# A change to a kernel

A Trainium2 kernel in raw Bass. Each change is traced through the code before it is run; then its result is given, and at the end why.

## The inputs

From the reference program:

~~~python
D_MODEL = 1024
BATCH = 1
SEQ = 512
DEPTH = 2
HEAD_DIM = 64
NSA_Q_HEADS = 6
NSA_KV_HEADS = 2
NSA_HPG = NSA_Q_HEADS // NSA_KV_HEADS
NSA_WIDTH = NSA_Q_HEADS * HEAD_DIM
N_BRANCH = 3
NSA_KV_COLS = N_BRANCH * 2 * NSA_KV_HEADS * HEAD_DIM
CMP_BLOCK = 32
CMP_STRIDE = 16
CMP_HIDDEN = 64
SEL_BLOCK = 64
SEL_TOP_N = 16
WINDOW = 512
FORCE_SCORE = 1.0e4
GLA_HEADS = 6
GLA_DK = 32
GLA_DV = 64
GLA_WIDTH = GLA_HEADS * GLA_DV
GLA_GATE_RANK = 16
GLA_GATE_NORM = 16.0
GLA_CHUNK = 64
POOL_WINDOWS = (2, 4, 8, 16)
POOL_GROUPS = 4
POOL_GROUP = 64
POOL_WIDTH = POOL_GROUPS * POOL_GROUP
MIX_WIDTH = NSA_WIDTH + GLA_WIDTH + POOL_WIDTH
SPLIT_SIZES = (NSA_WIDTH, NSA_KV_COLS, NSA_Q_HEADS * N_BRANCH,
               GLA_HEADS * GLA_DK, GLA_HEADS * GLA_DK, GLA_WIDTH, GLA_GATE_RANK, GLA_WIDTH,
               POOL_WIDTH)
P_IN = sum(SPLIT_SIZES)
D_FF = 4 * D_MODEL
ROPE_THETA = 500000.0
ROPE_DIM = HEAD_DIM // 4
Q_BLOCK = 128
SEL_Q_BLOCK = 32
LN_EPS = 1e-5
NA_QC = 16
def setup_inputs(seed=0):
    out = dict(first_inputs(seed))
    for name, value in second_inputs(seed + 1).items():
        if name != "x":
            out[name + "_2"] = value
    return out
def setup_inputs(seed=0):
    import zlib
    import numpy as np
    out = dict(_drawn_inputs(seed))
    spreads = {}
    factors = {'cmp_pos': 8.815,
     'gla_w_gate2': 2.931,
     'gla_b_gate': 8.0,
     'gla_norm_g': 22.282,
     'pool_scale': 25.904,
     'b_sink_2': 8.0}
    for name, (base, spread) in spreads.items():
        noise = np.random.default_rng([zlib.crc32(name.encode()), seed]).standard_normal(out[name].shape)
        drawn = base * np.exp(spread * noise) if base else spread * noise
        out[name] = __import__('jax').numpy.asarray(drawn.astype(out[name].dtype))
    for name, factor in factors.items():
        out[name] = (out[name] * factor).astype(out[name].dtype)
    return out
~~~

## The kernel

This version passes the check below. Parts that the changes do not touch are left out, as marked.

~~~python
from contextlib import ExitStack, contextmanager
import numpy as np
import concourse.bass as bass
from concourse import mybir
F32 = mybir.dt.float32
F32R = mybir.dt.float32r
ALU = mybir.AluOpType
ACT = mybir.ActivationFunctionType
AX = mybir.AxisListType
P = 128
S = 512
D = 1024
DC = D // P
QT = S // P
UNIT = 1024
# ... lines 16 to 18 left out
FF2C = 2816 // P
HD = 64
N_CMP = 31
BIG_NEG = -1.0e30
FLOOR = -1.0e20
Q0, KC, VC, KS, KW, VS, VW, GV, GQ, GQX, GK, GKX, GO, PU = 0, 3, 4, 5, 6, 7, 8, 9, 12, 13, 14, 15, 16, 19
N_PROJ = 21
GLR_ROW, GATE_ROW = 64, 96
SM_W1, SM_POS, SM_W2, SM_G2, SM_PW = 0, 4096, 4160, 4288, 4480
SM_W = 4608
V_LN = 0
V_RMS = 64
V_BG, V_NG, V_PS, V_SINK = 192, 196, 202, 206
V_N = 222
T_COS, T_SIN, T_ICNT, T_RESET, T_CAUS, T_CMP, T_GLA, T_B64, T_ROT = (
    0, 512, 1024, 2048, 2560, 3072, 3200, 3328, 3456)
T_N = 3584
A_COS, A_SIN, A_ROT, A_M0, A_M1 = 0, 512, 1024, 1152, 3200
# ... lines 37 to 46 stand in the diff
    def __init__(self, eng):
        self.eng, self.n, self.loops = eng, {}, []
    def at(self, name, back=0, div=1, mult=1):
        v = (self.n.get(name, 0) // div - back) * mult
        for i, per in self.loops:
            k = per.get(name, 0) // div * mult
            if k:
                v = i * k + v
        return v
# ... lines 56 to 65 left out
    def wait(self, sem, k=1):
        self.tick(sem.name, k)
        self.eng.wait_ge(sem, self.at(sem.name))
# ... lines 69 to 79 left out
def build(nc, stream, x_t, p_t, small, vecs, tab1, tab_a, tab_b, consts, out):
    n_units = stream.shape[0]
    with ExitStack() as ctx:
        place = [16512]
        def at(name, shape, dt=F32, offset=None):
            size = int(np.prod(shape[1:])) * 4
            if offset is None:
                offset = place[0]
                place[0] += (size + 31) // 32 * 32
            return nc.alloc_sbuf_tensor_at(name, shape, dt, offset=offset)
        def sem(name):
            s = ctx.enter_context(nc.semaphore(name))
            return s
        h = at("h", [P, DC, S])
        x_at = place[0]
# ... lines 95 to 102 left out
        sq = [at(f"sq{i}", [P, S]) for i in range(2)]
        tmp = [at(f"tmp{i}", [P, S]) for i in range(2)]
# ... lines 105 to 110 left out
        vec = at("vec", [P, V_N])
        mix_at = place[0]
# ... lines 113 to 115 left out
        proj = at("proj", [P, N_PROJ, S], offset=o); o += N_PROJ * S * 4
        sm = at("sm", [P, SM_W], offset=o); o += SM_W * 4
        tb1 = at("tb1", [P, T_N], offset=o); o += T_N * 4
        vtok = at("vtok", [P, QT, 2, P], offset=o); o += QT * 2 * P * 4
        s1_at = o
        assert s1_at + 1056 * 4 <= mix_at + FF2C * 2 * S * 4, (s1_at - mix_at)
        gt = [at(f"gt{i}", [P, 2, S], offset=a_)
              for i, a_ in enumerate((y_at, s1_at, y_at + 4096))]
        at_gla = at("at_gla", [P, QT, 6, P], offset=y_at)
        st_gla = at("st_gla", [P, 8, 2, HD], offset=y_at + QT * 6 * P * 4)
        pt1 = [at(f"pt1_{i}", [P, 9 * P], offset=y_at + i * 9 * P * 4) for i in range(2)]
# ... lines 127 to 141 stand in the diff
        tba = at("tba", [P, A_N], offset=o); o += A_N * 4
        sca = [at(f"sca{i}", [P, 6 * P], offset=o + i * 6 * P * 4) for i in range(3)]; o += 18 * P * 4
        pta = [at(f"pta{i}", [P, 6 * P], offset=o + i * 6 * P * 4) for i in range(2)]; o += 12 * P * 4
        otok = [at(f"otok{i}", [P, QT, P], offset=o + i * QT * P * 4) for i in range(2)]; o += 2 * QT * P * 4
# ... lines 146 to 151 left out
        scb = [at(f"scb{i}", [P, 3 * P], offset=o + i * 3 * P * 4) for i in range(3)]; o += 9 * P * 4
        ptb = [at(f"ptb{i}", [P, 3 * P], offset=o + i * 3 * P * 4) for i in range(2)]; o += 6 * P * 4
        otokb = [at(f"otokb{i}", [P, QT, P], offset=o + i * QT * P * 4) for i in range(2)]; o += 2 * QT * P * 4
# ... lines 155 to 165 left out
        bank = [ctx.enter_context(nc.psum_tensor(f"bank{i}", [P, S], F32)) for i in range(8)]
# ... lines 167 to 179 left out
        x_hi, x_ready = sem("x_hi"), sem("x_ready")
# ... lines 181 to 186 left out
        rot_done, rope_used, rope_done = sem("rot_done"), sem("rope_used"), sem("rope_done")
        turned, turn_read = sem("turned"), sem("turn_read")
        z_done, gk_act, gk_done = sem("z_done"), sem("gk_act"), sem("gk_done")
        gla_exp, gla_in, gla_kend = sem("gla_exp"), sem("gla_in"), sem("gla_kend")
        ds_done, st_done = sem("ds_done"), sem("st_done")
# ... lines 192 to 201 stand in the diff
        blk_turned = sem("blk_turned")
        blk_act, blk_dve = sem("blk_act"), sem("blk_dve")
        pv_done, o_done, o_read = sem("pv_done"), sem("o_done"), sem("o_read")
        ot_turned, ot_hi, ot_ready = sem("ot_turned"), sem("ot_hi"), sem("ot_ready")
# ... lines 206 to 211 left out
        def jobs_nsa():
            for c in range(3):
                for g in range(2):
                    r = slice(g * HD, g * HD + HD)
                    for t in range(QT):
                        n = (t + 1) * P
                        q = proj[r, Q0 + c, t * P:t * P + P]
                        caus = tb1[:, T_CAUS + (QT - 1 - t) * P:T_CAUS + QT * P]
                        yield dict(kind="nsa", t=t, g=g, head=g * 3 + c, segs=[
                            ([(q, kc_c[r, 0:N_CMP])], tb1[:, T_CMP + t * 32:T_CMP + t * 32 + N_CMP],
                             [vc_c[0:N_CMP, r]], 0),
                            ([(q, proj[r, KS, 0:n])], caus, [vtok[:, k, 0, r] for k in range(t + 1)], 1),
                            ([(q, proj[r, KW, 0:n])], caus, [vtok[:, k, 1, r] for k in range(t + 1)], 2)])
        def jobs_a():
            for g in range(2):
                r = slice(g * HD, g * HD + HD)
                for t in range(QT):
                    ts = slice(t * P, t * P + P)
                    yield dict(kind="a", t=t, g=g, head=g, segs=[
                        ([(aq[r, 0, ts], aq[r, 3, :])], tba[:, A_M0 + t * S:A_M0 + t * S + S],
                         [av[:, k, 0, r] for k in range(QT)], 0),
                        ([(aq[r, 1, ts], aq[r, 4, ts]), (aq[r, 2, ts], aq[r, 5, ts])], tba[:, A_M1:A_M1 + 2 * P],
                         [av[:, t, 1, r], av[:, t, 2, r]], 0)])
        def jobs_b(c4):
            for c in range(4):
                for g in range(2):
                    r = slice(g * HD, g * HD + HD)
                    for t in range(QT):
                        lo, hi = max(t - 1, 0), min(t + 2, QT)
                        yield dict(kind="b", t=t, g=g, head=8 * c4 + 4 * g + c, segs=[
                            ([(bk[r, 2 + c, t * P:t * P + P], bk[r, 0, lo * P:hi * P])],
                             tbb[:, B_M + (lo - t + 1) * P:B_M + (hi - t + 1) * P],
                             [bv[:, k, r] for k in range(lo, hi)], 0)])
# ... lines 245 to 258 left out
        def outs_a(pair):
            view = [ao[:, pair, e, :].rearrange("p (j c r) -> p j c r", c=4, r=4) for e in range(2)]
            return (*view, True)
        def outs_b(c4):
            return [(bo[:, c4 * 4 + k, 0, :], bo[:, c4 * 4 + k, 1, :], False) for k in range(4)]
# ... lines 264 to 270 stand in the diff
            c = Count(sp)
            def load(k, wait=True):
                if wait:
                    sp.wait_ge(split_done, c.at("unit", back=3))
                sp.dma_start(raw[k % 4][:, :], stream[c.at("unit"), :, :]).then_inc(raw_in[k % 4], 16)
# ... lines 276 to 323 left out
            def link(ins):
                ins.then_inc(pool_step, 1)
                c.wait(pool_step)
# ... lines 327 to 389 left out
        def _(pe):
            c = Count(pe)
            def unit(bk_, cols, src, chunks, start, stop, last=True, ready=None, also=None):
# ... lines 393 to 403 left out
                if last:
                    mm.then_inc(unit_done, 1)
# ... lines 406 to 408 left out
            def tile(src, spread=(range(8),), ready=None, also=None):
                t = c.next_tile()
                if c.n[f"used{t}"] > 1:
# ... lines 412 to 418 stand in the diff
                    tile(src, spread, *((ready, also) if k == 0 else ()))
                with c.loop(n // per - 1, unit=per * len(spread), **(TILES4 if per == 4 else TILES2)):
                    for k in range(per):
                        tile(src, spread)
            def read_all():
                for t in range(2):
                    pe.wait_ge(bank_free[t], c.at(f"used{t}"))
                if c.n.get("pairs", 0):
                    pe.wait_ge(ot_ready, c.n["pairs"])
# ... lines 428 to 446 left out
            def rope(ap, rot, waited=False, banks=(2, 3)):
# ... lines 448 to 453 left out
                pe.matmul(bank[banks[c.n.get("rope", 0) % n]][:, :], rot, ap, start=True, stop=True).then_inc(rot_done, 1)
                c.tick("rope")
            def turn(groups, banks=(4, 5)):
                for g in groups:
                    k, n = c.n.get("turn", 0), len(banks)
                    if k >= n:
                        pe.wait_ge(turn_read, c.at("turn", back=n - 1))
                    for i, (dst, src) in enumerate(g):
# ... lines 462 to 471 stand in the diff
                    for si, seg in enumerate(jobs[j]["segs"]):
                        n = c.n.get("scored", 0)
# ... lines 474 to 519 left out
                def turn_out(k):
                    pe.wait_ge(o_read, c.n["o"] // 8 * 2)
                    dst = bank_of_group()
                    for t in range(QT):
                        mm = pe.transpose(dst[:, t * P:t * P + P], ot[k % 2][:, t, :], ident[:, :])
                    mm.then_inc(blk_turned, 1)
                scores(0)
                scores(1)
                if last_turns is not None:
                    last_turns()
                    pe.wait_ge(turn_read, c.n["turn"])
                copied = {0: turns(0)}
                n_jobs = len(jobs)
                for j in range(n_jobs):
                    if j + 2 < n_jobs:
                        scores(j + 2)
                    if j + 1 < n_jobs:
                        copied[j + 1] = turns(j + 1)
# ... lines 538 to 545 stand in the diff
                    r = slice(half * 64, half * 64 + 64)
                    for hh in range(6):
                        gi, q = hh // 4, hh % 4
                        mm = pe.matmul(bank[(2, 3, 6, 7)[half * 2 + gi]][q * 32:q * 32 + 32, n // 2 * HD:n // 2 * HD + HD],
                                       gt[2][r, :, :].rearrange("p a s -> p (a s)")[:, t * 192 + hh * 32:t * 192 + hh * 32 + 32],
                                       gv_t(r, t, hh), start=True, stop=True, skip_group_check=True)
                mm.then_inc(ds_done, 1)
# ... lines 553 to 573 left out
            def prepare(k):
# ... lines 575 to 592 left out
                if 18 <= k:
                    c.wait(go_sq)
                    pe.matmul(bank[6][:, :], tb1[:, T_B64:T_B64 + P], sq[0][:, :], start=True, stop=True).then_inc(go_stat, 1)
                if 17 <= k < 20:
# ... lines 597 to 602 stand in the diff
                    rope(proj[:, ROPED[k], :], tb1[:, T_ROT:T_ROT + P], True, (5,))
                if k in TURNED:
                    ch = TURNED[k]
# ... lines 606 to 609 left out
            def pool_mix():
                for k in range(2):
# ... lines 612 to 637 stand in the diff
                    c.wait(consts_in, 48)
                for k in range(1, N_PROJ):
# ... lines 640 to 650 stand in the diff
                    for k in range(4):
# ... lines 652 to 662 left out
            for layer in range(DEPTH):
                ffn2()
                stat_sq()
                first = dict(ready=x_ready, also=square_sum)
                if layer == 0:
# ... lines 668 to 673 stand in the diff
                                rope(aq[:, k - 1, :], tba[:, A_ROT:A_ROT + P])
# ... lines 675 to 681 stand in the diff
                        if n >= 2:
# ... lines 683 to 686 left out
                else:
# ... lines 688 to 693 stand in the diff
                                rope(bk[:, k - 1, :], tbb[:, B_ROT:B_ROT + P])
                            if k == 2:
                                turn_chunk(bk[:, 1, :], 1)
                        read_all()
                        rope(bk[:, 5, :], tbb[:, B_ROT:B_ROT + P], True)
# ... lines 699 to 705 stand in the diff
                            tile(bo)
# ... lines 707 to 710 left out
                for n in range(2):
                    pe.wait_ge(split_done, c.at("unit") + 1)
# ... lines 713 to 722 left out
        def _(act):
# ... lines 724 to 743 left out
            def link(ins):
                ins.then_inc(act_step, 1)
                c.wait(act_step)
# ... lines 747 to 786 left out
            def square_of(src):
                k = c.n.get("sqs", 0)
                act.wait_ge(acc_done, c.at("acc") + 1)
# ... lines 790 to 796 stand in the diff
                    n, t = c.n.get("job", 0) // 4 % 2, job["t"]
# ... lines 798 to 821 left out
                def pair_out(k):
                    src = tmp[k % 2][:, :]
                    if group():
                        act.wait_ge(blk_turned, c.n["blk_turned"])
                        if c.n.get("pairs", 0):
                            act.wait_ge(ot_ready, c.n["pairs"])
                        act.activation(src, bank[5][:, :], ACT.Copy).then_inc(blk_act, 1)
                        act.wait_ge(blk_act, c.n["blk"] // 2 + c.n["blk"] % 2)
                    else:
                        act.wait_ge(blk_dve, c.n["blk"] // 2)
                    c.tick("pairs")
# ... lines 833 to 838 stand in the diff
                    if j + 1 < n_jobs:
# ... lines 840 to 848 stand in the diff
                w0 = grp[0][3]
                first = 0 if w0 == P else P
                if len(grp) * P > first:
                    ins = act.activation(pt_[:, gi * 512 + first:gi * 512 + len(grp) * P], src[:, first:len(grp) * P], ACT.Copy)
                if first:
                    ins = act.activation(pt_[0:w0, 0:P], src[0:w0, 0:P], ACT.Copy)
                ins.then_inc(done, 1)
# ... lines 856 to 866 left out
            for layer in range(DEPTH):
                def prepare(k):
                    if k in (3, 4):
# ... lines 870 to 874 left out
                        act.activation(gt[0][0:w, i, :], gt[0][0:w, i, :], ACT.Ln, bias=1.0).then_inc(gk_act, 1)
                    if k in (5, 6):
                        i, w = k - 5, (128, 64)[k - 5]
                        c.wait(gk_done)
                        act.activation(gt[2][0:w, i, :], gt[0][0:w, i, :], ACT.Exp, scale=1.0 / 16).then_inc(gla_exp, 1)
                        act.activation(gt[1][0:w, i, :], gt[0][0:w, i, :], ACT.Exp, scale=-1.0 / 16).then_inc(gla_exp, 1)
                    if k in (7, 8):
# ... lines 882 to 887 stand in the diff
                    if 17 <= k < 20:
                        if k > 17:
                            c.wait(go_out)
                        link(act.activation(prod[0][:, :], proj[:, GO + k - 17, :], ACT.Exp, scale=-1.0))
                        link(act.activation(prod[0][:, :], prod[0][:, :], ACT.Ln, bias=1.0))
# ... lines 893 to 922 stand in the diff
                        c.next_tile()
                layer_norm(V_LN + 32 * layer, V_LN + 32 * layer + 8, True)
                def up4(i):
                    for k in range(4):
                        units(1)
                        b = c.next_tile()
                        act.activation(tmp[k % 2][:, :], bank[b][:, :], ACT.Relu).then_inc(relu_done, 1)
# ... lines 930 to 963 left out
            for layer in range(DEPTH):
# ... lines 965 to 970 left out
                if layer == 0:
                    for pair in range(4):
# ... lines 973 to 979 stand in the diff
                            square_of(bank[n % 2 * 2 + j][:, :])
                else:
                    for c4 in range(2):
# ... lines 983 to 989 stand in the diff
                rms_post()
# ... lines 991 to 1009 left out
        def _(dve):
# ... lines 1011 to 1028 left out
            def link(ins):
                ins.then_inc(dve_step, 1)
                c.wait(dve_step)
            def free(ins):
                ins.then_inc(bank_free[c.next_tile()], 1)
            def lo_of(dst, src, hi, done):
                dve.tensor_tensor(dst, src, hi.bitcast(F32), ALU.subtract).then_inc(done, 1)
                c.tick(f"made {done.name}")
# ... lines 1037 to 1094 left out
            def rope(ap, cos, sin, banks=(2, 3)):
                c.wait(rot_done)
                k = c.n.get("rope", 0)
                dve.tensor_tensor(tmp[k % 2][:, :], bank[banks[k % len(banks)]][:, :], sin, ALU.mult).then_inc(rope_used, 1)
                link(dve.tensor_tensor(ap, ap, cos, ALU.mult))
                dve.wait_ge(rope_used, k + 1)
                dve.tensor_tensor(ap, ap, tmp[k % 2][:, :], ALU.add).then_inc(rope_done, 1)
                c.tick("rope")
            def turned_into(dst, src, banks=(4, 5)):
                c.wait(turned)
# ... lines 1105 to 1111 stand in the diff
                    n, t = c.n.get("job", 0) // 4 % 2, job["t"]
                    nsa = job["kind"] == "nsa"
# ... lines 1114 to 1172 left out
                def pair_out(k):
                    src = tmp[k % 2][:, :]
                    if group():
                        dve.wait_ge(blk_turned, c.n["blk_turned"])
                        if c.n.get("pairs", 0):
                            dve.wait_ge(ot_ready, c.n["pairs"])
                        dve.tensor_copy(src, bank[6][:, :]).then_inc(blk_dve, 1)
                        dve.wait_ge(blk_dve, c.n["blk"] // 2)
                    c.tick("pairs")
                    c.wait(ot_hi)
                    hi = outs[k][0].bitcast(F32)
                    dve.tensor_tensor(outs[k][1], in_order(outs[k], src), hi, ALU.subtract).then_inc(ot_ready, 1)
                masks(0)
                masks(1)
                if last_turns is not None:
                    last_turns()
                copies(0)
                n_jobs = len(jobs)
                for j in range(n_jobs):
                    if j + 2 < n_jobs:
                        masks(j + 2)
                    if j + 1 < n_jobs:
# ... lines 1195 to 1203 stand in the diff
                if len(grp) * P > first:
                    ins = dve.tensor_copy(pt_[:, gi * 512 + first:gi * 512 + len(grp) * P], src[:, first:len(grp) * P])
                if first:
                    ins = dve.tensor_copy(pt_[0:w0, 0:P], src[0:w0, 0:P])
                ins.then_inc(done, 1)
            def prepare(layer, k):
# ... lines 1210 to 1238 left out
                if k == 12:
# ... lines 1240 to 1248 left out
                    ins.then_inc(st_done, 1)
                if 13 <= k < 17:
                    c.wait(am_done)
                    for hh in range(6):
                        ins = dve.scalar_tensor_tensor(
# ... lines 1254 to 1259 stand in the diff
                    link(dve.tensor_tensor(prod[0][:, :], prod[0][:, :], proj[:, GO + cc, :], ALU.mult))
# ... lines 1261 to 1263 left out
                    dve.tensor_tensor(proj[:, GO + cc, :], tmp[1][:, :], prod[0][:, :], ALU.mult).then_inc(go_out, 1)
                    c.wait(go_out)
                if 17 <= k < 20:
                    c.wait(go_done)
                    dve.tensor_copy(tmp[0][0:64, :], bank[2][0:64, :])
                    dve.tensor_copy(tmp[0][64:128, :], bank[3][64:128, :]).then_inc(go_copied, 1)
# ... lines 1270 to 1319 stand in the diff
                for j in (1, 5):
# ... lines 1321 to 1326 left out
            for layer in range(DEPTH):
# ... lines 1328 to 1335 stand in the diff
                        b = bank[c.n.get("tile", 0) % 2]
# ... lines 1337 to 1379 left out
            for layer in range(DEPTH):
# ... lines 1381 to 1387 left out
                if layer == 0:
                    for pair in range(4):
                        for k in range(9):
                            units(1)
                            b = bank[c.n["tile"] % 2]
# ... lines 1393 to 1406 stand in the diff
                            c.wait(sq_done)
                            dve.tensor_copy(y[:, 2 * n + j, :], bank[n % 2 * 2 + j][:, :]).then_inc(emb_read, 1)
                else:
# ... lines 1410 to 1415 stand in the diff
                                rope(bk[:, k - 1, :], tbb[:, B_COS:B_COS + S], tbb[:, B_SIN:B_SIN + S])
# ... lines 1417 to 1423 stand in the diff
                residual(g + 24, g + 32)
# ... lines 1425 to 1441 left out
    pos = np.arange(S, dtype=f)
# ... lines 1443 to 1464 left out
    t1 = np.concatenate([cos, sin, icnt, reset, mask(4 * P, 3 * P, lambda d: d <= 0), cmp_, gla, b64, rot], 1)
# ... lines 1466 to 1566 left out
    t1, ta, tb, cs = tables()
# ... lines 1568 to 1581 left out
~~~

## The check

Each version is built for the chip and then run in the instruction-level simulator with its race detector on. The run must end, and the outputs must be finite and agree with the reference within bounds. A version can fail by a data race, a semaphore race, a deadlock, NaN or inf, wrong values, a read of memory that it has not written, or a refusal by the build. The simulator fills memory that was never written with NaN and refuses most reads of bytes that still belong to an earlier tile. The race detector takes semaphore waits and drains, with what follows from them, as order. Queue order serves between TensorE's matmuls and transposes, except in the row-tile case below; on another engine it does not order a compute instruction's write after an earlier compute instruction's read, whatever the distance. It also counts as data races, when nothing orders them, two engines on one PSUM bank and 32-partition quadrant, reads included; two matmuls from different row tiles of one tiling mode into one bank and quadrant; and two Pool instructions in which different Q7 cores both read or both write the same 16 partitions, the cores being counted from each operand's start partition. A wait on an engine's compute instruction covers its earlier compute instructions. Most reads of SBUF or PSUM bytes last written under another tensor's name are refused, padding included.

## Change 1, to the kernel above

~~~diff
--- before.py
+++ after.py
@@ -37,10 +37,10 @@
 A_N = 3456
 B_COS, B_SIN, B_ROT, B_M = 0, 512, 1024, 1152
 B_N = 1536
-ORDER = (GQX, GK, GKX, GQ, KC, GV, GV + 1, GV + 2, KS, KW, Q0, Q0 + 1, Q0 + 2, PU, PU + 1,
-         GO, GO + 1, GO + 2, VS, VW, VC)
-ROPED = {5: KC, 9: KS, 11: Q0, 12: Q0 + 1, 13: Q0 + 2, 14: KW}
-TURNED = {7: GV, 8: GV + 1, 9: GV + 2, 10: GK, 11: GKX, 18: GQX, 19: VS, 20: VW}
+ORDER = (GQX, GK, GKX, GQ, KC, GV, GV + 1, GV + 2, KS, KW, VC, Q0, Q0 + 1, PU, PU + 1,
+         GO, GO + 1, GO + 2, Q0 + 2, VS, VW)
+ROPED = {5: KC, 9: KS, 10: KW, 12: Q0, 13: Q0 + 1, 19: Q0 + 2}
+TURNED = {7: GV, 8: GV + 1, 9: GV + 2, 10: GK, 11: GKX, 18: GQX, 20: VS}
 TILES4 = dict(tile=4, used0=2, used1=2)
 TILES2 = dict(tile=2, used0=1, used1=1)
 class Count:
@@ -127,15 +127,14 @@
         sc1 = [at(f"sc1_{i}", [P, 1056], offset=a_)
                for i, a_ in enumerate((y_at + 18 * P * 4, s1_at, mix_at + GQ * S * 4))]
         win = at("win", [P, S], offset=s1_at + 1056 * 4 + 320)
-        xp = [at(f"xp{i}", [P, 32, 32], offset=x_at + i * 4096) for i in range(2)]
-        kc_c = at("kc_c", [P, 32], offset=x_at + 8192)
-        vc_c = at("vc_c", [32, P], offset=x_at + 8320)
-        hid = at("hid", [P, 2, 32], offset=x_at + 8832)
+        kc_c = at("kc_c", [P, 32], offset=s1_at + 1056 * 4 + 320 + QT * P * 4)
+        vc_c = at("vc_c", [32, P], offset=s1_at + 1056 * 4 + 320 + QT * P * 4 + 128)
+        hid = at("hid", [P, 2, 32], offset=s1_at + 1056 * 4 + 320 + QT * P * 4 + 640)
         gate_c = at("gate_c", [P, QT, 18], offset=s1_at + 1056 * 4)
         cmpb = at("cmpb", [P, 2], offset=s1_at + 1056 * 4 + 288)
         otok1 = [at(f"otok1_{i}", [P, QT, P], offset=a_)
                  for i, a_ in enumerate((s1_at + 1056 * 4 + 320, y_at + 18 * P * 4 + 1056 * 4))]
-        assert s1_at + 1056 * 4 + 320 + QT * P * 4 <= mix_at + FF2C * 2 * S * 4
+        assert s1_at + 1056 * 4 + 320 + QT * P * 4 + 896 <= mix_at + FF2C * 2 * S * 4
         o = mix_at
         aq = at("aq", [P, 9, S], offset=o); o += 9 * S * 4
         av = at("av", [P, QT, 3, P], offset=o); o += QT * 3 * P * 4
@@ -192,10 +191,10 @@
         am_done, am_read = sem("am_done"), sem("am_read")
         go_done, go_copied, go_sq, go_stat = sem("go_done"), sem("go_copied"), sem("go_sq"), sem("go_stat")
         go_rstd, go_silu, go_out = sem("go_rstd"), sem("go_silu"), sem("go_out")
-        mx_hi, mx_ready = sem("mx_hi"), sem("mx_ready")
-        pooled, pool_mm = sem("pooled"), sem("pool_mm")
-        cmp_in, cmp_mm, cmp_bias, cmp_hid, cmp_out, cmp_ready = (
-            sem("cmp_in"), sem("cmp_mm"), sem("cmp_bias"), sem("cmp_hid"), sem("cmp_out"), sem("cmp_ready"))
+        mx_hi = sem("mx_hi")
+        pooled, pool_mm, pool_read = sem("pooled"), sem("pool_mm"), sem("pool_read")
+        cmp_mm, cmp_bias, cmp_hid, cmp_out, cmp_ready = (
+            sem("cmp_mm"), sem("cmp_bias"), sem("cmp_hid"), sem("cmp_out"), sem("cmp_ready"))
         gate_exp, gate_in = sem("gate_exp"), sem("gate_in")
         scored, score_read = sem("scored"), sem("score_read")
         max_ready, exp_done = sem("max_ready"), sem("exp_done")
@@ -264,7 +263,7 @@
         def in_order(out_, src):
             return src.rearrange("p (r c j) -> p j c r", r=4, c=4) if out_[2] else src
         def o_bank(job, head, s):
-            return (7, 0, 1)[s] if job["kind"] == "nsa" else (7, 0)[head % 2]
+            return (7, 0, 1)[s] if job["kind"] == "nsa" else (7, 4)[head % 2]
         block = ctx.enter_context(nc.Block())
         @block.sync
         def _(sp):
@@ -412,7 +411,7 @@
                     pe.wait_ge(bank_free[t], c.at(f"used{t}", back=1))
                 for n, chunks in enumerate(spread):
                     pe.wait_ge(split_done, c.at("unit") + 1)
-                    unit(bank[t], [j * P for j in range(len(chunks))], src, chunks, n == 0, n == len(spread) - 1,
+                    unit(bank[t], [kc % 8 * P for kc in chunks], src, chunks, n == 0, n == len(spread) - 1,
                          ready=ready, also=also)
             def tiles_of(n, per, src, spread=(range(8),), ready=None, also=None):
                 for k in range(per):
@@ -462,10 +461,10 @@
                         mm = pe.transpose(dst(bank[banks[k % n]]), src, ident[:src.shape[0], :src.shape[0]])
                     mm.then_inc(turned, 1)
                     c.tick("turn")
-            def turn_chunk(ap, back):
+            def turn_chunk(ap, back, banks=(4, 5)):
                 b = (c.n["tile"] - 1 - back) % 2
                 pe.wait_ge(bank_free[b], c.at(f"used{b}"))
-                turn([[(lambda b, i=i: b[:, i * P:i * P + P], ap[:, i * P:i * P + P]) for i in range(QT)]])
+                turn([[(lambda b, i=i: b[:, i * P:i * P + P], ap[:, i * P:i * P + P]) for i in range(QT)]], banks)
             def attend(jobs, sc, pt, ot, last_turns=None):
                 jobs = list(jobs)
                 def scores(j):
@@ -538,8 +537,8 @@
                     values(j, copied[j])
                     if pair_done(j):
                         turn_out(j // 8 - 1)
-                turn_out(n_jobs // 8 - 1)
                 c.tick("pairs", n_jobs // 8)
+                return lambda: turn_out(n_jobs // 8 - 1)
             def ds():
                 for n in range(8):
                     t, half = n // 2, n % 2
@@ -597,6 +596,30 @@
                     if k > 17:
                         c.wait(go_copied)
                     gla_out(k - 17)
+                if k in (14, 15):
+                    kind = k - 14
+                    if kind == 0:
+                        pe.wait_ge(rope_used, c.n["rope"])
+                        c.wait(rope_done, 5)
+                    w1 = lambda r, j: sm[r, SM_W1 + kind * 2048 + j * HD:SM_W1 + kind * 2048 + j * HD + HD]
+                    for g in range(2):
+                        r = slice(g * HD, g * HD + HD)
+                        for j in range(32):
+                            src = proj[r, (KC, VC)[kind], j:j + 16 * (N_CMP - 1) + 1:16]
+                            pe.matmul(bank[5][r, kind * 32:kind * 32 + N_CMP], w1(r, j), src, start=j == 0, stop=j == 31, skip_group_check=True)
+                        for j in range(32):
+                            mm = pe.matmul(bank[5][r, kind * 32 + N_CMP:kind * 32 + 32], w1(r, j),
+                                           sm[r, SM_POS + 32 * kind + j:SM_POS + 32 * kind + j + 1], start=j == 0, stop=j == 31, skip_group_check=True)
+                    mm.then_inc(cmp_mm, 1)
+                if k == 18:
+                    c.wait(cmp_hid)
+                    for g in range(2):
+                        r = slice(g * HD, g * HD + HD)
+                        pe.matmul(bank[7][r, 0:N_CMP], sm[r, SM_W2:SM_W2 + HD], hid[r, 0, 0:N_CMP], start=True, stop=True, skip_group_check=True)
+                        mm = pe.matmul(bank[(7, 5)[g]][0:N_CMP, P:P + HD], hid[r, 1, 0:N_CMP], sm[r, SM_W2 + HD:SM_W2 + 2 * HD], start=True, stop=True, skip_group_check=True)
+                    mm.then_inc(cmp_out, 1)
+                if k == 19:
+                    c.wait(cmp_ready)
                 if k in ROPED:
                     if k == 5:
                         c.wait(tab_in, 16)
@@ -612,26 +635,9 @@
                     c.wait(pooled)
                     for e in range(2):
                         r = slice(e * HD, e * HD + HD)
-                        mm = pe.matmul(bank[4 + 2 * k + e][r, :], sm[r, SM_PW + k * HD:SM_PW + k * HD + HD], proj[r, PU + k, :],
+                        mm = pe.matmul(bank[6 + k][r, :], sm[r, SM_PW + k * HD:SM_PW + k * HD + HD], proj[r, PU + k, :],
                                        start=True, stop=True)
                     mm.then_inc(pool_mm, 1)
-            def compress():
-                for kind in range(2):
-                    c.wait(cmp_in)
-                    for g in range(2):
-                        r = slice(g * HD, g * HD + HD)
-                        for j in range(32):
-                            mm = pe.matmul(bank[(2, 0)[kind] + g][r, 0:32], sm[r, SM_W1 + kind * 2048 + j * HD:SM_W1 + kind * 2048 + j * HD + HD],
-                                           xp[kind][r, j, :], start=j == 0, stop=j == 31, skip_group_check=True)
-                    mm.then_inc(cmp_mm, 1)
-                c.wait(cmp_hid, 4)
-                c.wait(mx_hi, 5)
-                for g in range(2):
-                    r = slice(g * HD, g * HD + HD)
-                    pe.matmul(bank[6 + g][r, 0:N_CMP], sm[r, SM_W2:SM_W2 + HD], hid[r, 0, 0:N_CMP], start=True, stop=True, skip_group_check=True)
-                    mm = pe.matmul(bank[4 + g][0:N_CMP, r], hid[r, 1, 0:N_CMP], sm[r, SM_W2 + HD:SM_W2 + 2 * HD], start=True, stop=True, skip_group_check=True)
-                mm.then_inc(cmp_out, 1)
-                c.wait(cmp_ready)
             for layer in range(DEPTH):
                 tile(x, ready=x_ready)
                 if layer == 0:
@@ -640,11 +646,14 @@
                     tile(x)
                     prepare(k)
                 c.wait(go_copied)
-                pe.wait_ge(turn_read, c.n["turn"])
-                read_all()
-                pool_mix()
-                compress()
-                attend(jobs_nsa(), sc1, pt1, otok1)
+                c.wait(rope_done)
+                def last_turns():
+                    turn_chunk(proj[:, VW, :], 0, (4,))
+                    read_all()
+                    c.wait(go_out, 3)
+                    pool_mix()
+                    c.wait(pool_read, 2)
+                attend(jobs_nsa(), sc1, pt1, otok1, last_turns)()
                 c.wait(x_ready, 5)
                 read_all()
                 with c.loop(2, unit=4, **TILES4):
@@ -668,6 +677,8 @@
                     for pair in range(4):
                         for k in range(9):
                             tile(x, **(first if pair == k == 0 else {}))
+                            if pair and k == 0:
+                                out_()
                             if pair == 0 and k == 1:
                                 c.wait(tab_in, 16)
                             if 1 <= k < 7:
@@ -675,7 +686,8 @@
                             if k >= 7:
                                 turn_chunk(aq[:, k - 1, :], 1)
                         c.wait(rope_done, 6)
-                        attend(jobs_a(), sca, pta, otok, lambda: turn_chunk(aq[:, 8, :], 0))
+                        out_ = attend(jobs_a(), sca, pta, otok, lambda: turn_chunk(aq[:, 8, :], 0))
+                    out_()
                     read_all()
                     for n in range(4):
                         pe.wait_ge(split_done, c.at("unit") + 1)
@@ -688,6 +700,8 @@
                     for c4 in range(2):
                         for k in range(6):
                             tile(x, **(first if c4 == k == 0 else {}))
+                            if c4 and k == 0:
+                                out_()
                             if c4 == 0 and k == 1:
                                 c.wait(tab_in, 16)
                             if k in (1, 3, 4, 5):
@@ -699,7 +713,8 @@
                         c.wait(rope_done, 4)
                         c.tick("rope_done")
                         pe.wait_ge(rope_used, c.n["rope"])
-                        attend(jobs_b(c4), scb, ptb, otokb, lambda: pe.wait_ge(rope_done, c.n["rope_done"]))
+                        out_ = attend(jobs_b(c4), scb, ptb, otokb, lambda: pe.wait_ge(rope_done, c.n["rope_done"]))
+                    out_()
                     read_all()
                     with c.loop(2, unit=4, **TILES4):
                         for k in range(4):
@@ -790,7 +805,7 @@
                 act.activation(sq[k % 2][:, :], src, ACT.Square).then_inc(sq_done, 1)
                 c.tick("sqs")
                 c.tick("acc")
-            def attend(jobs, sc, pt, outs):
+            def attend(jobs, sc, pt, outs, last_turns=None, later=None):
                 jobs = list(jobs)
                 def exps(j):
                     job = jobs[j]
@@ -833,6 +848,8 @@
                     act.activation(outs[k][0], in_order(outs[k], src), ACT.Copy).then_inc(ot_hi, 1)
                 exps(0)
                 exps(1)
+                if last_turns is not None:
+                    last_turns()
                 copies(0)
                 n_jobs = len(jobs)
                 for j in range(n_jobs):
@@ -840,9 +857,11 @@
                         copies(j + 1)
                     if j + 2 < n_jobs:
                         exps(j + 2)
+                    if later is not None and j == 2:
+                        later()
                     if pair_done(j):
                         pair_out(j // 8 - 1)
-                pair_out(n_jobs // 8 - 1)
+                return lambda: pair_out(n_jobs // 8 - 1)
             def log_exp():
                 act.preload_act_table_set("natural_log_exp_and_others")
             def copy_group(pt_, gi, grp, src, done):
@@ -882,6 +901,10 @@
                         i, w = k - 7, (128, 64)[k - 7]
                         c.wait(gk_done)
                         act.activation(gt[0][0:w, i, :], gt[0][0:w, i, :], ACT.Exp, scale=1.0 / 16).then_inc(gla_exp, 1)
+                    if k == 16:
+                        c.wait(cmp_bias)
+                        act.activation(hid[:, :, 0:N_CMP], sq[1][:, 64:128].rearrange("p (a n) -> p a n", a=2)[:, :, 0:N_CMP],
+                                       ACT.Exp, scale=-2.0 * 0.7978845608028654).then_inc(gate_exp, 1)
                     if k >= 18:
                         c.wait(go_stat)
                         rstd(bank[6][:, :], 1)
@@ -893,30 +916,25 @@
                         act.activation(prod[0][:, :], prod[0][:, :], ACT.Exp, scale=-1.0).then_inc(go_silu, 1)
                         c.wait(go_copied)
                         act.activation(sq[0][:, :], tmp[0][:, :], ACT.Square).then_inc(go_sq, 1)
+                    if k == 19:
+                        c.wait(cmp_ready)
+                        act.activation(gate_c[:, :, :], gate_c[:, :, :], ACT.Exp, scale=-1.0).then_inc(gate_exp, 1)
+                def scale_pooled():
+                    for k in range(2):
+                        c.wait(pool_mm)
+                        ps = V_PS + 2 * layer + k
+                        act.activation(proj[:, PU + k, :], bank[6 + k][:, :], ACT.Copy, scale=vec[:, ps:ps + 1]).then_inc(pool_read, 1)
+                def mixed_hi():
+                    c.wait(pool_read, 2)
+                    for m, ch in enumerate((GO, GO + 1, GO + 2, PU, PU + 1)):
+                        act.activation(x[:, 3 + m, 0, :], proj[:, ch, :], ACT.Copy).then_inc(mx_hi, 1)
                 for k in range(N_PROJ):
                     units(1)
                     c.next_tile()
                     prepare(k)
                 c.wait(go_out)
-                for cc in range(3):
-                    act.activation(x[:, 3 + cc, 0, :], proj[:, GO + cc, :], ACT.Copy).then_inc(mx_hi, 1)
-                for k in range(2):
-                    c.wait(pool_mm)
-                    ps = V_PS + 2 * layer + k
-                    for e in range(2):
-                        r = slice(e * HD, e * HD + HD)
-                        ins = act.activation(proj[r, PU + k, :], bank[4 + 2 * k + e][r, :], ACT.Copy, scale=vec[r, ps:ps + 1])
-                    link(ins)
-                    act.activation(x[:, 6 + k, 0, :], proj[:, PU + k, :], ACT.Copy).then_inc(mx_hi, 1)
-                for kind in range(2):
-                    for g in range(2):
-                        r = slice(g * HD, g * HD + HD)
-                        c.wait(cmp_bias)
-                        act.activation(hid[r, kind, 0:N_CMP], tmp[0][r, 64:64 + N_CMP], ACT.Exp,
-                                       scale=-2.0 * 0.7978845608028654).then_inc(gate_exp, 1)
-                c.wait(cmp_ready)
-                act.activation(gate_c[:, :, :], gate_c[:, :, :], ACT.Exp, scale=-1.0).then_inc(gate_exp, 1)
-                attend(jobs_nsa(), sc1, pt1, [(x[:, k, 0, :], x[:, k, 1, :], False) for k in range(3)])
+                attend(jobs_nsa(), sc1, pt1, [(x[:, k, 0, :], x[:, k, 1, :], False) for k in range(3)],
+                       scale_pooled, mixed_hi)()
                 with c.loop(2, split=4, unit_done=4, **TILES4):
                     for k in range(4):
                         units(1)
@@ -973,7 +991,10 @@
                         for k in range(9):
                             units(1)
                             c.next_tile()
-                        attend(jobs_a(), sca, pta, [outs_a(pair)])
+                            if pair and k == 0:
+                                out_()
+                        out_ = attend(jobs_a(), sca, pta, [outs_a(pair)])
+                    out_()
                     for n in range(4):
                         units(1)
                         for j in range(2):
@@ -983,7 +1004,10 @@
                         for k in range(6):
                             units(1)
                             c.next_tile()
-                        attend(jobs_b(c4), scb, ptb, outs_b(c4))
+                            if c4 and k == 0:
+                                out_()
+                        out_ = attend(jobs_b(c4), scb, ptb, outs_b(c4))
+                    out_()
                     with c.loop(2, split=4, unit_done=4, sqs=4, acc=4, **TILES4):
                         for k in range(4):
                             tile_square(1)
@@ -1105,7 +1129,7 @@
                 k = c.n.get("turn", 0)
                 dve.tensor_copy(dst, src(bank[banks[k % len(banks)]])).then_inc(turn_read, 1)
                 c.tick("turn")
-            def attend(jobs, sc, pt, ot, outs, last_turns=None):
+            def attend(jobs, sc, pt, ot, outs, last_turns=None, later=None):
                 jobs = list(jobs)
                 def masks(j):
                     job = jobs[j]
@@ -1195,9 +1219,11 @@
                         copies(j + 1)
                     if jobs[j]["t"] == QT - 1:
                         norm(j)
+                    if later is not None and j == 2:
+                        later()
                     if pair_done(j):
                         pair_out(j // 8 - 1)
-                pair_out(n_jobs // 8 - 1)
+                return lambda: pair_out(n_jobs // 8 - 1)
             def copy_group(pt_, gi, grp, src, done):
                 w0 = grp[0][3]
                 first = 0 if w0 == P else P
@@ -1254,6 +1280,26 @@
                             at_gla[:, k - 13, hh, :], bank[(2, 3, 6, 7)[hh % 4]][:, hh // 4 * P:hh // 4 * P + P], 3.0e38,
                             tb1[:, T_GLA:T_GLA + P], ALU.min, ALU.mult)
                     ins.then_inc(am_read, 1)
+                z, u, t = (sq[1][:, i * 64:i * 64 + 64].rearrange("p (a n) -> p a n", a=2) for i in range(3))
+                if k == 16:
+                    c.wait(cmp_mm, 2)
+                    link(dve.tensor_copy(cmpb[:, :], bank[5][:, N_CMP:64:32]))
+                    for kind in range(2):
+                        ins = dve.tensor_scalar(z[:, kind, 0:N_CMP], bank[5][:, kind * 32:kind * 32 + N_CMP],
+                                                cmpb[:, kind:kind + 1], None, ALU.add)
+                    link(ins)
+                    link(dve.tensor_tensor(t[:, :, 0:N_CMP], z[:, :, 0:N_CMP], z[:, :, 0:N_CMP], ALU.mult))
+                    link(dve.tensor_scalar(t[:, :, 0:N_CMP], t[:, :, 0:N_CMP], 0.044715, 1.0, ALU.mult, ALU.add))
+                    dve.tensor_tensor(u[:, :, 0:N_CMP], t[:, :, 0:N_CMP], z[:, :, 0:N_CMP], ALU.mult).then_inc(cmp_bias, 1)
+                if k == 17:
+                    c.wait(gate_exp)
+                    link(dve.tensor_scalar(t[:, :, 0:N_CMP], hid[:, :, 0:N_CMP], 1.0, None, ALU.add))
+                    link(dve.reciprocal(t[:, :, 0:N_CMP], t[:, :, 0:N_CMP]))
+                    dve.tensor_tensor(hid[:, :, 0:N_CMP], t[:, :, 0:N_CMP], z[:, :, 0:N_CMP], ALU.mult).then_inc(cmp_hid, 1)
+                if k == 20:
+                    c.wait(gate_exp)
+                    link(dve.tensor_scalar(gate_c[:, :, :], gate_c[:, :, :], 1.0, None, ALU.add))
+                    link(dve.reciprocal(gate_c[:, :, :], gate_c[:, :, :]))
                 if k >= 18:
                     cc = k - 18
                     c.wait(go_silu)
@@ -1270,50 +1316,22 @@
                 if k in ROPED:
                     rope(proj[:, ROPED[k], :], tb1[:, T_COS:T_COS + S], tb1[:, T_SIN:T_SIN + S], (5,))
                 if k in TURNED:
-                    ch = TURNED[k]
-                    three = lambda b: b[:, :].rearrange("p (t d) -> p t d", t=QT)
-                    kt_ = gt[2][:, :, :].rearrange("p a s -> p (a s)")[:, 0:QT * 192].rearrange("p (t d) -> p t d", t=QT)
-                    turned_into(*{
-                        GK: (kt_[:, :, 0:128], three),
-                        GKX: (kt_[:, :, 128:192], lambda b: b[:, 0:256].rearrange("p (t d) -> p t d", t=QT)),
-                        VS: (vtok[:, :, 0, :], three), VW: (vtok[:, :, 1, :], three),
-                        GQX: (gate_c[:, :, :], lambda b: three(b)[:, :, GATE_ROW:GATE_ROW + 18]),
-                    }.get(ch, (proj[:, ch, :], lambda b: b[:, :])), (4,))
-            def compress():
-                for kind in range(2):
-                    src = proj[:, (KC, VC)[kind], :]
-                    win = bass.AP(tensor=src.tensor, offset=src.offset, ap=[list(src.ap[0]), [1, 32], [16, N_CMP]])
-                    dve.tensor_copy(xp[kind][:, :, 0:N_CMP], win)
-                    pos = sm[:, SM_POS + 32 * kind:SM_POS + 32 * kind + 32]
-                    dve.tensor_copy(xp[kind][:, :, N_CMP:32].rearrange("p j o -> p (j o)"), pos).then_inc(cmp_in, 1)
-                for m, ch in enumerate((GO, GO + 1, GO + 2, PU, PU + 1)):
-                    c.wait(mx_hi)
-                    lo_of(x[:, 3 + m, 1, :], proj[:, ch, :], x[:, 3 + m, 0, :], x_ready)
-                z, t1 = tmp[0], tmp[1]
-                for kind in range(2):
-                    c.wait(cmp_mm)
+                    turned_chunk(TURNED[k])
+                if k == 18:
+                    c.wait(cmp_out)
+                    dve.tensor_copy(kc_c[:, 0:N_CMP], bank[7][:, 0:N_CMP])
                     for g in range(2):
-                        r = slice(g * HD, g * HD + HD)
-                        ps = bank[(2, 0)[kind] + g][r, 0:32]
-                        link(dve.tensor_copy(cmpb[r, 0:1], ps[:, N_CMP:32]))
-                        zz = z[r, 0:N_CMP]
-                        link(dve.tensor_scalar(zz, ps[:, 0:N_CMP], cmpb[r, 0:1], None, ALU.add))
-                        link(dve.tensor_tensor(t1[r, 0:N_CMP], zz, zz, ALU.mult))
-                        link(dve.tensor_scalar(t1[r, 0:N_CMP], t1[r, 0:N_CMP], 0.044715, 1.0, ALU.mult, ALU.add))
-                        dve.tensor_tensor(z[r, 64:64 + N_CMP], t1[r, 0:N_CMP], zz, ALU.mult).then_inc(cmp_bias, 1)
-                        c.wait(gate_exp)
-                        link(dve.tensor_scalar(t1[r, 0:N_CMP], hid[r, kind, 0:N_CMP], 1.0, None, ALU.add))
-                        link(dve.reciprocal(t1[r, 64:64 + N_CMP], t1[r, 0:N_CMP]))
-                        dve.tensor_tensor(hid[r, kind, 0:N_CMP], t1[r, 64:64 + N_CMP], zz, ALU.mult).then_inc(cmp_hid, 1)
-                c.wait(cmp_out)
-                for g in range(2):
-                    r = slice(g * HD, g * HD + HD)
-                    dve.tensor_copy(kc_c[r, 0:N_CMP], bank[6 + g][r, 0:N_CMP])
-                    ins = dve.tensor_copy(vc_c[0:N_CMP, r], bank[4 + g][0:N_CMP, r])
-                ins.then_inc(cmp_ready, 1)
-                c.wait(gate_exp)
-                link(dve.tensor_scalar(gate_c[:, :, :], gate_c[:, :, :], 1.0, None, ALU.add))
-                link(dve.reciprocal(gate_c[:, :, :], gate_c[:, :, :]))
+                        ins = dve.tensor_copy(vc_c[0:N_CMP, g * HD:g * HD + HD], bank[(7, 5)[g]][0:N_CMP, P:P + HD])
+                    ins.then_inc(cmp_ready, 1)
+            def turned_chunk(ch):
+                three = lambda b: b[:, :].rearrange("p (t d) -> p t d", t=QT)
+                kt_ = gt[2][:, :, :].rearrange("p a s -> p (a s)")[:, 0:QT * 192].rearrange("p (t d) -> p t d", t=QT)
+                turned_into(*{
+                    GK: (kt_[:, :, 0:128], three),
+                    GKX: (kt_[:, :, 128:192], lambda b: b[:, 0:256].rearrange("p (t d) -> p t d", t=QT)),
+                    VS: (vtok[:, :, 0, :], three), VW: (vtok[:, :, 1, :], three),
+                    GQX: (gate_c[:, :, :], lambda b: three(b)[:, :, GATE_ROW:GATE_ROW + 18]),
+                }.get(ch, (proj[:, ch, :], lambda b: b[:, :])), (4,))
             c.wait(consts_in, 48)
             dve.tensor_scalar(nsink[:, :], vec[:, V_SINK:V_SINK + 16], -1.0, None, ALU.mult)
             for layer in range(DEPTH):
@@ -1328,8 +1346,12 @@
                 for k in range(N_PROJ):
                     copy_tile(proj[:, ORDER[k], :])
                     prepare(layer, k)
-                compress()
-                attend(jobs_nsa(), sc1, pt1, otok1, [(x[:, k, 0, :], x[:, k, 1, :], False) for k in range(3)])
+                def mixed_lo():
+                    for m, ch in enumerate((GO, GO + 1, GO + 2, PU, PU + 1)):
+                        c.wait(mx_hi)
+                        lo_of(x[:, 3 + m, 1, :], proj[:, ch, :], x[:, 3 + m, 0, :], x_ready)
+                attend(jobs_nsa(), sc1, pt1, otok1, [(x[:, k, 0, :], x[:, k, 1, :], False) for k in range(3)],
+                       lambda: turned_chunk(VW), mixed_lo)()
                 with c.loop(2, hi_done=4, unit_done=4, **TILES4) as i:
                     for k in range(4):
                         units(1)
@@ -1393,14 +1415,17 @@
                             view = [t[:, :].rearrange("p (j c r) -> p r c j", c=4, r=4) for t in (b, rs_in)]
                             free(dve.tensor_tensor(aq[:, k, :].rearrange("p (r c j) -> p r c j", r=4, c=4),
                                                    *view, ALU.mult))
+                            if pair and k == 0:
+                                out_()
                             if pair == 0 and k == 1:
                                 c.wait(tab_in, 16)
                             if 1 <= k < 7:
                                 rope(aq[:, k - 1, :], tba[:, A_COS:A_COS + S], tba[:, A_SIN:A_SIN + S])
                             if k >= 7:
                                 turned_into(av[:, :, k - 7, :], lambda b: b[:, :].rearrange("p (t d) -> p t d", t=QT))
-                        attend(jobs_a(), sca, pta, otok, [outs_a(pair)],
-                               lambda: turned_into(av[:, :, 2, :], lambda b: b[:, :].rearrange("p (t d) -> p t d", t=QT)))
+                        out_ = attend(jobs_a(), sca, pta, otok, [outs_a(pair)],
+                                      lambda: turned_into(av[:, :, 2, :], lambda b: b[:, :].rearrange("p (t d) -> p t d", t=QT)))
+                    out_()
                     for n in range(4):
                         units(1)
                         for j in range(2):
@@ -1410,6 +1435,8 @@
                     for c4 in range(2):
                         for k in range(6):
                             scale_tile(bk[:, k, :])
+                            if c4 and k == 0:
+                                out_()
                             if c4 == 0 and k == 1:
                                 c.wait(tab_in, 16)
                             if k in (1, 3, 4, 5):
@@ -1417,7 +1444,8 @@
                             if k == 2:
                                 turned_into(bv[:, :, :], lambda b: b[:, :].rearrange("p (t d) -> p t d", t=QT))
                         rope(bk[:, 5, :], tbb[:, B_COS:B_COS + S], tbb[:, B_SIN:B_SIN + S])
-                        attend(jobs_b(c4), scb, ptb, otokb, outs_b(c4))
+                        out_ = attend(jobs_b(c4), scb, ptb, otokb, outs_b(c4))
+                    out_()
                     with c.loop(2, hi_done=4, unit_done=4, sq_done=4, **TILES4) as i:
                         for k in range(4):
                             copy_tile_sq(y[:, i * 4 + k, :], 1)
~~~

### Trace

1. The hunks, in order.
   - `ORDER` moves VC to index 10 and Q0+2 to 18. `ROPED` and `TURNED` get new keys.
   - `xp` is dropped; `kc_c`, `vc_c` and `hid` move from x_at to behind `win`.
   - Semaphores: `mx_ready` and `cmp_in` go, `pool_read` comes.
   - `o_bank` becomes (7, 4) for kinds a and b. Weight columns become `kc % 8 * P`.
   - `turn_chunk` takes `banks`. The last `turn_out`/`pair_out` of each `attend` is returned, and for kinds a and b called later.
   - Compression moves into `prepare` at k = 14 to 20: bank 5, bank 7, `sq[1]`, `cmpb`, `hid`.
   - `pool_mix` uses banks 6 and 7, inside `last_turns`. The `x` hi/lo copies go to `later`, at j == 2.

2. Space. If the mix region starts at mix_at, s1_at is 43008+18432+14336+4096 = 79872. The new end is 79872+4224+320+2048+896 = 87360, against 90112. `kc_c` takes 128 bytes, `vc_c` 512, `hid` 256: exactly 896. `otok1_0` and `win` end where `kc_c` starts, so nothing overlaps.

3. Order tables. Indices: KC 4, KS 8, KW 9, VC 10, Q0 11, Q0+1 12, Q0+2 18, VS 19, VW 20. Ropes at 5, 9, 10, 12, 13, 19 each follow their tile by one. VS turns at 20 and VW in `last_turns`. PU (13, 14) and GO (15 to 17) have not moved.

4. PE at k = 14. Five ropes are behind it, so `c.wait(rope_done, 5)` matches. The fifth rope is DVE's k = 13 work, after the copy of VC at k = 10, which also orders VC. `rope_used` frees bank 5. The largest source slice is j = 31: 31 + 480 = 511, in range. In bank 5, g = 0 writes partitions 0-63 from row tile 0 and g = 1 writes 64-127 from row tile 64, so quadrants stay apart. Starting column 31 clears bits only; the finished sums in 0:31 remain, because the Trainium skill's PSUM page says `first_mm` clears bits, not data.

5. DVE at k = 16. `c.wait(cmp_mm, 2)` follows both kinds. Slice `N_CMP:64:32` is columns 31 and 63, the two position sums. z, u, t are `sq[1]` columns 0:64, 64:128, 128:192; each dependent operation is linked. ACT waits `cmp_bias`, reads 64:128 and writes `hid`. DVE at k = 17 waits `gate_exp`, which also orders its overwrite of t. `gate_exp` gets 1 at k = 16 and 1 at k = 19, against waits at 17 and 20.

6. PE at k = 18. `cmp_hid` covers DVE's earlier `am_read` reads of bank 7 and its reads of bank 5. Does bank 7 quadrant 0 see two row tiles? kc for g = 0 and vc for g = 0 both use rows 0-63; vc for g = 1 comes from rows 64-127 but goes to bank 5. No clash there. PE waits `cmp_ready` at k = 19 before the rope into bank 5, and that wait also publishes `kc_c` and `vc_c`.

7. `gate_c`. DVE turns GQX at k = 18 before the `cmp_ready` increment, ACT exponentiates after `cmp_ready`, and DVE finishes at k = 20 after `gate_exp`.

8. Cycles at k = 17 to 20. ACT 17 waits `go_copied` from DVE 17, which needs `gate_exp` from ACT 16. PE 18 needs `go_sq` from ACT 17 and `cmp_hid` from DVE 17. DVE 18 needs `cmp_out` from PE 18. ACT 19 needs `cmp_ready` from DVE 18. DVE 20 needs `gate_exp` from ACT 19. Every edge points backwards.

9. Scratch of the rope at k = 19. It is the first rope inside the GLA output stage, where `tmp[0]` is live. Its index is 5 in the first layer and 11 in the second, so it writes `tmp[1]`, not `tmp[0]`. DVE's last read of `tmp[1]` is closed by `c.wait(go_out)` at k = 19. Whether ACT's `rstd(bank[6][:, :], 1)` at k = 20 also writes `tmp[1]` lies in omitted lines. If it does, nothing printed orders it after the rope: `go_sq` of k = 19 waits only for `go_copied`, which DVE issues before its rope. This stays open.

10. NSA `last_turns`. PE issues scores(0) and scores(1), turns VW in bank 4, then waits `read_all` and `go_out` 3, which follows ACT's `rstd` read of bank 6. DVE's bank 7 reads ended at `cmp_ready`. `pool_mix` writes bank 6+k, one row tile per 64 partitions. ACT waits `pool_mm`, scales and increments `pool_read`; PE waits for 2 before turns(0) and values(0). ACT and DVE reach their parts after two jobs' exps and masks. No cycle shows.
    Score banks are in omitted lines. The earlier code already turned in banks 4 and 5 after scores(0) and scores(1) of kind a, which suggests bank 4 is not a score bank there.

11. `later` at j == 2. ACT overwrites `x` only after exps that followed PE scores, hence after the last projection tile. It waits `pool_read` 2, then makes five `mx_hi`; DVE makes five `x_ready`, matching PE's `c.wait(x_ready, 5)`. GO was published by ACT's third `go_out` wait.

12. Deferred outputs. PE issues tile 0 of the next pair, then `turn_out`; ACT and DVE call `out_()` after the same tile. Tiles use banks 0 and 1, and o now uses 7 and 4, so tile 0 meets no unread output. Could a turn at k = 7 (k = 2 for kind b) overwrite bank 4 or 5 too early? It waits for a `bank_free` that DVE gives after its `out_()`. That contains `c.wait(ot_hi)`, hence ACT's bank 5 read, and DVE's norm reads of bank 4 are earlier still. Rope's `tmp` writes also come after DVE's `out_()`. The last `out_()` runs before `read_all`, which waits `ot_ready` for all pairs.

13. `rope_done` accounting. PE now ticks 6 per NSA layer, equal to the increments. An uncounted or pre-counted amount in omitted lines cannot be judged. The columns `kc % 8` equal the old ones for any run of chunks that starts at a multiple of eight in order; the callers' spreads are partly omitted.

14. Weighing. The printed lines show no certain fault. The riskiest new access is the rope at k = 19 writing `tmp[1]`. On the DVE side `c.wait(go_out)` closes it; towards ACT's `rstd` it rests on unseen lines. The compression chain closes through `cmp_mm`, `cmp_bias`, `gate_exp`, `cmp_hid`, `cmp_out` and `cmp_ready`. The forecast is a pass, with a data race as the main alternative.

Verdict before the run: it passes the check (chance of passing: 66 in 100).

### Result

The version failed with a data race.

~~~text
PsumBankConflict: PSUM bank conflict (core 0): DVE READ(bank4) and the earlier PE WRITE(bank4) both use PSUM bank 4, partitions 0-31, and nothing orders them: the earlier instruction is PE instruction #950 and engine DVE is only synchronized with PE instructions through #947.
Prior Instruction I-1734 :  PE Matmult out=[dt.float32@bank4_set:[[512, 128], [1, 128]]] in=[dt.float32@proj_75_set+3072:[[10752, 64], [1, 128]], dt.float32@proj_75_set:[[10752, 64], [1, 128]]] start_tensor_calc=True stop_tensor_calc=True tile_size=(64, 128) tile_position=(0, 0)  update:S[scored]++1
Current Instruction I-16198 : DVE TensorCopy wait:S[turned]>=7 out=[dt.float32@vtok_78_set:[[1024, 128], [256, 4], [1, 128]]] in=[dt.float32@bank4_set:[[512, 128], [1, 512]]]  update:S[turn_read]++1
  Fil
~~~

## Trying a fix

The write is PE #950, incrementing `scored`: its operands are Q0 and KW of the first NSA job, so it is the window segment of scores(0), in bank 4. The read is DVE's copy at `turned` 7, into `vtok` slot 0: the VS turn of k = 20. DVE is synchronized with PE only through #947; the rest is cut. The change removed `pe.wait_ge(turn_read, c.n["turn"])`, so PE writes scores before that copy has read bank 4. That wait must return. The same slip remains in `last_turns`: the VW turn enters bank 4 after scores(0) and scores(1), while a window segment there is likely unread. Bank 5 suits it: its last rope read precedes `rope_done`, and `attend` waits for `turn_read` before turns(0).

~~~diff
--- before.py
+++ after.py
@@ -648,6 +648,7 @@
                 c.wait(go_copied)
                 c.wait(rope_done)
+                pe.wait_ge(turn_read, c.n["turn"])
                 def last_turns():
-                    turn_chunk(proj[:, VW, :], 0, (4,))
+                    turn_chunk(proj[:, VW, :], 0, (5,))
                     read_all()
                     c.wait(go_out, 3)
@@ -1332,5 +1333,5 @@
                     VS: (vtok[:, :, 0, :], three), VW: (vtok[:, :, 1, :], three),
                     GQX: (gate_c[:, :, :], lambda b: three(b)[:, :, GATE_ROW:GATE_ROW + 18]),
-                }.get(ch, (proj[:, ch, :], lambda b: b[:, :])), (4,))
+                }.get(ch, (proj[:, ch, :], lambda b: b[:, :])), (5,) if ch == VW else (4,))
             c.wait(consts_in, 48)
             dve.tensor_scalar(nsink[:, :], vec[:, V_SINK:V_SINK + 16], -1.0, None, ALU.mult)
~~~

PE now waits for all seven turn reads before it scores, and DVE makes the seventh without needing any score, so no cycle arises. The VW turn and its copy both name bank 5, free since the last rope, and the following `turn_read` wait protects the first block group. No count or space total changes. The risk is a second fault in the parts not yet reached: the pooling mix, the deferred outputs or left-out lines. Chance of passing: 77 in 100.

The patched version failed with a data race.

~~~text
RaceCondition: Single-core race (core 0)
WRITE(tmp0_64) without proper synchronization with prior op READ(tmp0_64) which is DVE instruction #1535, but this WRITE is only synchronized with DVE instructions through #1534.
Prior Instruction I-18829 : DVE TensorTensor wait:S[ot_hi]>=7 out=[dt.float32r@ao_107_set+512:[[4096, 128], [1, 512]]] in=[dt.float32@tmp0_64_set:[[512, 128], [1, 32], [32, 4], [128, 4]], dt.float32@ao_107_set:[[4096, 128], [1, 512]]] op=AluOpType.subtract  update:S[ot_ready]++1
Current Instruction I-18835 : DVE TensorTensor wait:S[rot_done]>=19 out=[dt.float32@tmp0_64_set:[[512, 128], [1, 512]]] in=[dt.float32@bank2_set:[[512, 128], [1, 512]], dt.float32@tba_99_set+512:[[3456, 128], [1, 512]]] op=AluOpType.mult  update:S[rope_used]++1
~~~

### A second try, on top of the first

The bank 4 fault no longer shows; another, hidden behind it, does. DVE's deferred `pair_out` of pair 0, waiting for `ot_hi` 7, reads `tmp[0]` in instruction #1535 to make the low half. The overwrite is the first rope of pair 1: `rot_done` 19 is rope index 6 + 6 + 6 = 18, hence `tmp[0]` again, and DVE is synchronized with itself only through #1534. The line that set it off is the call of `out_()` between tile 0 and the ropes; before, a whole projection restart did not have that read just ahead in this loop body. Queue order does not cover a write after a read on DVE. One repair is for DVE to wait for its own `ot_ready`. Kind b calls `out_()` in the same place, so it gets the wait too.

~~~diff
--- before.py
+++ after.py
@@ -1419,4 +1419,5 @@
                             if pair and k == 0:
                                 out_()
+                                dve.wait_ge(ot_ready, c.n["pairs"])
                             if pair == 0 and k == 1:
                                 c.wait(tab_in, 16)
@@ -1439,4 +1440,5 @@
                             if c4 and k == 0:
                                 out_()
+                                dve.wait_ge(ot_ready, c.n["pairs"])
                             if c4 == 0 and k == 1:
                                 c.wait(tab_in, 16)
~~~

Each `pair_out` on DVE ticks `pairs` once and increments `ot_ready` once, so the waited count is exactly that of the last low-half write, already issued on the same queue: no deadlock. It covers both `tmp` buffers, and `c.wait(ot_hi)` already covers ACT's read. No increment is added. The remaining risk lies in phases not yet reached, namely the kind b outputs and the second layer's compression. Chance of passing: 80 in 100.

The patched version passed the check.

The pass confirms that both races are gone, though the patched version was not run on a chip. The patch cures both by making each overwrite wait for the read before it. PE's scores(0) now follow the VS copy. Moving VW to bank 5 guesses at left-out score banks, and neither it nor the kind b wait was tested alone. "A whole projection restart" explains nothing: the moved `out_()` is what matters. The second try also named the second layer's compression among the phases not yet reached. That was wrong: both NSA layers precede kind a, as its own count of 6 + 6 + 6 ropes shows.

## Why change 1 failed

Both faults follow one rule: a write needs an order after the earlier read of the same bytes or, between engines, of the same bank and quadrant. The check states it, and the Trainium skill's PSUM page states it for banks. DVE's own wait on `turned` orders only the transpose before its read, not PE's next write. `c.wait(rope_done)` reaches DVE only to its rope of k = 19. Before the change the deleted `turn_read` wait gave that order.

The `tmp[0]` race needs the same order within DVE, where queue order does not serve. Before the change the subtract stood ahead of tile 0's copy on DVE. PE's next rope likely waited for that copy's `bank_free`, so `rot_done` carried the order.

On a chip, a TensorE write beside a VectorE read in one bank and quadrant raises `PSUM_COLLISION`, and the scores can replace the transpose before it is copied.

The trace in hindsight. Step 1 did not list the removed waits, and no step visited `pe.wait_ge(turn_read, c.n["turn"])`. Step 10 inferred from kind a that bank 4 "is not a score bank there" and carried this to NSA. The printed code pointed the other way: NSA outputs take `(7, 0, 1)`, `pair_out` reads banks 5 and 6, and three score segments are left with banks 2, 3 and 4. Step 3 placed VS's turn at k = 20, after the last rope, which already showed that `rope_done` does not cover its read.

Step 12's "Rope's `tmp` writes also come after DVE's `out_()`" took queue order for order, and the second run showed that race. The patched version closes it with `dve.wait_ge(ot_ready, c.n["pairs"])` after each deferred `out_()` ahead of a rope. Step 14 took the rope at k = 19 for the riskiest new access and forecast a pass; neither message concerns that rope.

To carry over. When a change deletes or delays a wait before a phase that reuses PSUM banks, find each bank's last access by another engine and check that a remaining wait reaches that very access; derive unprinted bank roles by elimination. When work is moved past the instruction whose semaphore covered it, check its scratch reads against the next write on the same engine.
